# A change to a kernel

A Trainium2 kernel in raw Bass. Each change is traced through the code before it is run; then its result is given, and at the end why.

## The inputs

From the reference program:

~~~python
D_MODEL = 1024
BATCH = 1
SEQ = 512
DEPTH = 1
CHUNK = 64
PLE_DIM = 256
POOL_WIDTH = D_MODEL // 4
POOL_GROUPS = 4
POOL_GROUP_DIM = POOL_WIDTH // POOL_GROUPS
POOL_WINDOWS = (2, 4, 8, 16)
ATTN_HEAD_DIM = 64
ATTN_HEADS = (3 * D_MODEL // 8) // ATTN_HEAD_DIM
ATTN_WIDTH = ATTN_HEADS * ATTN_HEAD_DIM
N_PREV_CHUNKS = 8
BAND_CHUNKS = N_PREV_CHUNKS + 1
REL_CLIP = 128
SSM_WIDTH = D_MODEL - POOL_WIDTH - ATTN_WIDTH
SSM_GROUP_DIM = 16
SSM_GROUPS = SSM_WIDTH // SSM_GROUP_DIM
SSM_STATE = 64
MIX_WIDTH = POOL_WIDTH + ATTN_WIDTH + SSM_WIDTH
IN_PROJ_WIDTH = POOL_WIDTH + 3 * ATTN_WIDTH + SSM_WIDTH
N_EXPERTS = 16
N_EXPERT_GROUPS = 4
EXPERTS_PER_GROUP = N_EXPERTS // N_EXPERT_GROUPS
TOP_K = 2
D_EXPERT = D_MODEL // 4
DN_ALPHA = (2 * DEPTH) ** 0.25
DN_BETA = (8 * DEPTH) ** -0.25
NORM_EPS = 1e-5
kernel_name = 'hybrid_pool_chunkattn_s5_grouped_moe'
~~~

The reference program's inputs, by name, type and shape:

~~~text
x: float32 [1, 512, 1024]
p: float32 [1, 1, 512, 256]
w_in: float32 [1, 1024, 1792]
w_out: float32 [1, 1024, 1024]
w_pool: float32 [1, 4, 64, 64]
pool_scale: float32 [1, 256]
rel_bias: float32 [1, 6, 257]
ssm_a_re: float32 [1, 24, 64]
ssm_a_im: float32 [1, 24, 64]
ssm_log_dt: float32 [1, 24]
ssm_b_re: float32 [1, 24, 64, 16]
ssm_b_im: float32 [1, 24, 64, 16]
ssm_c_re: float32 [1, 24, 16, 64]
ssm_c_im: float32 [1, 24, 16, 64]
ssm_d: float32 [1, 384]
w_glu: float32 [1, 384, 384]
b_glu: float32 [1, 384]
g_pool: float32 [1, 256]
g_attn: float32 [1, 384]
g_ssm: float32 [1, 384]
ln1_g: float32 [1, 1024]
ln1_b: float32 [1, 1024]
ln2_g: float32 [1, 1024]
ln2_b: float32 [1, 1024]
w_router: float32 [1024, 16]
router_bias: float32 [16]
w_exp_gate: float32 [1, 16, 1024, 256]
w_exp_up: float32 [1, 16, 1024, 256]
w_exp_down: float32 [1, 16, 256, 1024]
w_ple_gate: float32 [1, 1024, 1024]
w_ple_proj: float32 [1, 256, 1024]
~~~

## The kernel

This version passes the check below. Parts that the changes do not touch are left out, as marked.

~~~python
from contextlib import ExitStack
import numpy as np
import concourse.bass as bass
from concourse import mybir
F32 = mybir.dt.float32
F32R = mybir.dt.float32r
I32 = mybir.dt.int32
ALU = mybir.AluOpType
ACT = mybir.ActivationFunctionType
AX = mybir.AxisListType
P = 128
D = 1024
T = 512
NT = T // P
KD = D // P
POOL_W, ATT_W, SSM_W = 256, 384, 384
IN_W = POOL_W + 3 * ATT_W + SSM_W
HEADS, HD = 6, 64
# ... lines 19 to 21 left out
NC = T // CH
Q = G // 2
NE, DE = 16, 256
# ... lines 25 to 30 left out
KS = 6
CAP = P
OVER = 7
SLOT_TILES = NE + OVER
PAD = 4096
# ... lines 36 to 63 left out
            {0: (4, 0), 2: (4, 128), 3: (5, 0), 1: (3, 256)})
# ... lines 65 to 70 stand in the diff
PT_BANKS = (0, 6, 3)
PT_UNITS = [((0,), 0, 512), ((1, 3), 512, 512), ((2,), 1024, 256)]
def trunk(nc, io, out):
    with ExitStack() as ctx:
        def sb(name, shape, dt=F32):
            return ctx.enter_context(nc.sbuf_tensor(name, shape, dt))
# ... lines 77 to 79 left out
        RA = sb("region_a", [P, 14336])
        RB = sb("region_b", [P, 8192])
        RC = sb("region_c", [P, 9600])
        RE = sb("region_e", [P, 4096])
        RF = sb("region_f", [P, 4096])
        RG = sb("region_g", [P, 4096])
        RH = sb("region_h", [P, 7680])
        ident = sb("ident", [P, P])
        ones = sb("ones", [P, P])
# ... lines 89 to 94 stand in the diff
        ln_rs = sb("ln_rs", [P, NT, 2])
        att_mx = sb("att_mx", [P, HEADS, NT])
# ... lines 97 to 124 left out
        w_pg = RC[:, 0:8192].rearrange("p (k n) -> p k n", k=KD)
        rt = RC[:, 8192:9600]
        act_e = RC[:, 6144:7680].rearrange("p (r s n) -> p r s n", r=2, s=3)
        xT = RE[:, :].rearrange("p (k t) -> p k t", k=KD)
        hdT = RE[:, :].rearrange("p (k t) -> p k t", k=KD)
        hg = RE[:, :].rearrange("p (r n) -> p r n", r=4)
# ... lines 131 to 133 left out
        xh = RF[:, :].rearrange("p (t d) -> p t d", t=NT)
        qT = RG[:, 0:1536].rearrange("p (m t) -> p m t", m=3)
# ... lines 136 to 142 stand in the diff
        uT = RH[:, 0:1536].rearrange("p (m t) -> p m t", m=3)
        uch = RH[:, 1536:3072].rearrange("p (g c) -> p g c", g=G)
# ... lines 145 to 151 left out
        lng = RH[:, 3072:4096]
        lnb = RH[:, 4096:5120]
# ... lines 154 to 169 stand in the diff
        x_lo = over("tokens_lower", KS * P, H0 + 4 * 4096)
        act_hi = [over(f"act_upper{r}", DE, C0 + 4 * (6144 + 768 * r + 512)) for r in range(2)]
        act_lo = [over(f"act_lower{r}", DE, C0 + 4 * (7680 + DE * r)) for r in range(2)]
        bank = [ctx.enter_context(nc.psum_tensor(f"bank{i}", [P, 512], F32)) for i in range(8)]
        def dram(name, shape, dt=F32):
            return nc.dram_tensor(name, shape, dt, kind="Internal").ap()
# ... lines 176 to 196 stand in the diff
        wgt = sb("wgt", [P, 2, NT])
        S = {n: sem(n) for n in (
# ... lines 199 to 201 left out
            "kern_in kern_done rot_ready xrot_done "
# ... lines 203 to 214 stand in the diff
        eu_v = io["w_exp_up"].rearrange("e (p k) n -> e p (k n)", k=KD)
        ed_v = io["w_exp_down"].rearrange("e (p k) n -> e p (k n)", k=2)
        @block.sync
        def _(sp):
            def load(dst, src, signal):
                sp.dma_start(dst, src).then_inc(S[signal], 16)
# ... lines 221 to 227 left out
            load(w_k, w_in_v[:, :, POOL_W + ATT_W:POOL_W + 2 * ATT_W], "wqk_in")
            load(w_up, w_in_v[:, :, 0:POOL_W], "wup_in")
# ... lines 230 to 235 stand in the diff
            sp.wait_ge(S["pe_x"], 1)
            load(rcnt, io["rcnt"], "rc_in")
# ... lines 238 to 255 left out
            load(xh, io["x"].rearrange("(t p) d -> p t d", p=P), "xh_in")
# ... lines 257 to 264 stand in the diff
            load(lnb, io["ln"][1:2, :].partition_broadcast(P), "ln_in")
            sp.wait_ge(S["sq_added"], 5)
            def load_expert(b, e, first=False):
# ... lines 268 to 281 stand in the diff
            load(lnb2, io["ln"][3:4, :].partition_broadcast(P), "ln2_in")
            for e in range(NE - 4):
                sp.wait_ge(S["pe_gu"], e + 1)
                sp.dma_start(ebuf[e % 4][:, 0:2048], eg_v[e + 4]).then_inc(S[f"e_in{e % 4}"], 16)
                sp.dma_start(ebuf[e % 4][:, 2048:4096], eu_v[e + 4]).then_inc(S[f"e_in{e % 4}"], 16)
                if e >= 1:
                    sp.wait_ge(S["pe_dn"], e)
# ... lines 289 to 297 stand in the diff
                        e = sp.value_load(over_i[0:1, bass.ds(o + 1, 1)], min_val=0, max_val=NE - 1)
                        sp.wait_ge(S["o_col"], o + 1)
                        sp.dma_start(ebuf[0][:, 0:2048], eg_v[bass.ds(e, 1)].rearrange("o p n -> p (o n)")).then_inc(S["o_in"], 16)
                        sp.dma_start(ebuf[0][:, 2048:4096], eu_v[bass.ds(e, 1)].rearrange("o p n -> p (o n)")).then_inc(S["o_in"], 16)
                        sp.dma_start(ebuf[0][:, 4096:6144], ed_v[bass.ds(e, 1)].rearrange("o p n -> p (o n)")).then_inc(S["o_in"], 16)
# ... lines 303 to 312 stand in the diff
            sp.wait_ge(S["out_st"], 16 * NT)
        @block.gpsimd
        def _(gp):
            n = [0]
            def link(ins):
                n[0] += 1
                ins.then_inc(S["gp_step"], 1)
                gp.wait_ge(S["gp_step"], n[0])
# ... lines 321 to 323 left out
            link(g.affine_select(out=ident[:], in_=ident[:], compare_op=ALU.not_equal, fill=1.0, base=0,
                                 pattern=[[-1, P]], channel_multiplier=1))
# ... lines 326 to 334 stand in the diff
            gp.wait_ge(S["const_set"], 1)
# ... lines 336 to 342 stand in the diff
            link(g.memset(rot[:, 1, :, 0:1], 0.0))
# ... lines 344 to 382 left out
            g.tensor_tensor(a, a, plT, ALU.subtract).then_inc(S["pool_ready"], 1)
            def add_squares(i, group, r):
                gp.wait_ge(S["sq_done"], (2, 3, 5, 7, 8)[i])
                g.tensor_tensor(ssum[group], ssum[group], sq2[:, r, :], ALU.add).then_inc(S["sq_added"], 1)
# ... lines 387 to 393 left out
            add_squares(1, 1, 1)
# ... lines 395 to 431 stand in the diff
            with gp.If(n_over > 0):
                with gp.Fori(0, OVER) as o:
# ... lines 434 to 443 stand in the diff
        @block.scalar
        def _(ac):
            a = nc.scalar
            n = [0]
            def link(ins):
                n[0] += 1
                ins.then_inc(S["act_step"], 1)
                ac.wait_ge(S["act_step"], n[0])
# ... lines 452 to 535 left out
            def y_copy(m):
                ac.wait_ge(S["pe_y"], m + 1)
                a.activation(y_ch[:, 8 * m:8 * m + 8, :], bank[Y_BANKS[m]][:].rearrange("p (g c) -> p g c", g=8),
                             ACT.Copy).then_inc(S["y_evac"], 1)
# ... lines 540 to 573 left out
            a.activation(sq2[:, 0, :], bank[PM_BANKS[1]][:], ACT.Square, scale=vec[:, V_PS + 1:V_PS + 2]).then_inc(S["sq_done"], 1)
            pv_copy(0, ssum[2])
            ac.wait_ge(S["sq_added"], 2)
# ... lines 577 to 582 stand in the diff
                             scale=[1.0 / POOL_W, 1.0 / SSM_W, 1.0 / ATT_W][g]).then_inc(S["rms_sqrt"], 1)
            def hT_copy(t):
                for u in range(2):
# ... lines 586 to 591 stand in the diff
                    ac.wait_ge(S["ple_done"], k - 1)
                elif k == 0:
                    ac.wait_ge(S["sq_added"], 5)
                a.activation(ple_t[:, (k % 2) * 512:(k % 2) * 512 + 512], bank[PG_AT[k % 2]][:], ACT.Sigmoid).then_inc(S["ple_sig"], 1)
            for t in range(NT):
                ac.wait_ge(S["z_ready"], t + 1)
# ... lines 598 to 608 stand in the diff
                a.activation(hgT[:, r, 0:2, :], bank[B_TOK[0]][:, 0:2 * P].rearrange("p (k s) -> p k s", k=2), ACT.Copy)
                a.activation(x_hi[r][:, 0:2 * P], bank[B_TOK[0]][:, 2 * P:4 * P], ACT.Copy).then_inc(S["hgT_evac"], 1)
                a.activation(x_hi[r][:, 2 * P:6 * P], bank[B_TOK[1]][:], ACT.Copy).then_inc(S["hgT_evac"], 1)
            def gate_up_upper(b, loads):
                ac.wait_ge(S[f"e_in{b}"], 48 * loads)
                for c in range(KS // 2):
                    at = (KD - KS + 2 * c) * DE
                    a.activation(gu_hi[:].rearrange("p (u n) -> p u n", u=2)[:, :, 2 * c * DE:2 * (c + 1) * DE],
# ... lines 617 to 632 stand in the diff
                b = e % 4
                ac.wait_ge(S["pe_dn"], e + 1)
# ... lines 635 to 650 stand in the diff
# ... lines 651 to 676 left out
        def _(pe):
# ... lines 678 to 856 left out
            def turn_h(t):
                pe.wait_ge(S["h_ready"], t + 1)
                for u in range(2):
                    if t:
                        pe.wait_ge(S["hT_evac"], 2 * t - 1 + u)
                    elif u == 0:
                        pe.wait_ge(S["rms_sqrt"], 3)
# ... lines 864 to 911 stand in the diff
# ... lines 912 to 938 left out
            def turn_act(r):
# ... lines 940 to 952 stand in the diff
                for half in range(2):
                    for k in range(2):
                        last = mm(bank[B_DN[half]][:], act_e[:, r, 2, k * P:(k + 1) * P], w[:, k, half * 512:half * 512 + 512],
                                  start=(k == 0), stop=(k == 1))
                return last
# ... lines 958 to 960 left out
            def expert(e, b, loads, first=False, last=False):
# ... lines 962 to 969 left out
                if not first:
# ... lines 971 to 973 left out
                    else:
                        pe.wait_ge(S["ye_evac"], 2 * e - 2)
                    pe.wait_ge(S["dn_lo_set"], e)
# ... lines 977 to 985 stand in the diff
                for b in range(4):
                    expert(4 * blk + b, b, blk + 1)
# ... lines 988 to 997 stand in the diff
                        pe.wait_ge(S["o_hg"], 16 * (o + 1))
# ... lines 999 to 1007 left out
        def _(dv):
# ... lines 1009 to 1011 left out
            def link(ins):
                n[0] += 1
                ins.then_inc(S["dve_step"], 1)
                dv.wait_ge(S["dve_step"], n[0])
# ... lines 1016 to 1178 left out
            for m in range(3):
                dv.wait_ge(S["glu_sig"], m + 1)
# ... lines 1181 to 1186 stand in the diff
            def normalise_rows(t, signal, sqrt_signal, count):
                link(v.reciprocal(ln_rs[:, t, 1:2], ln_rs[:, t, 0:1]))
# ... lines 1189 to 1194 stand in the diff
                    dv.wait_ge(S["pe_wo"], 2 * t + half_ + 1)
                    cols = slice(half_ * 512, half_ * 512 + 512)
# ... lines 1197 to 1200 left out
                    last.then_inc(S["wo_read"], 1)
                    dv.wait_ge(S["wo_read"], 2 * t + half_ + 1)
                    link(v.bn_stats(ln_st[:, t, 6 * half_:6 * half_ + 6], xh[:, t, cols]))
# ... lines 1204 to 1209 stand in the diff
                dv.wait_ge(S["pe_pp"], k + 1)
                if half_ == 0:
                    dv.wait_ge(S["pe_hT"], 2 * t + 2)
                    dv.wait_ge(S[f"h_out{t}"], 16)
                cols = slice(half_ * 512, half_ * 512 + 512)
# ... lines 1215 to 1221 stand in the diff
            b_s = view(1).rearrange("p (t e) -> p t e", t=NT)
            pairs = rt[:, 128:128 + NT * EG * 6].rearrange("p (t g c) -> p t g c", t=NT, g=EG)
# ... lines 1224 to 1228 left out
            wsum = rt[:, 280:284]
            msk = view(5).rearrange("p (t e) -> p t e", t=NT)
            tie = view(6).rearrange("p (t e) -> p t e", t=NT)
            sel = [view(7).rearrange("p (t e) -> p t e", t=NT), view(8).rearrange("p (t e) -> p t e", t=NT)]
# ... lines 1233 to 1240 stand in the diff
            link(tt(pairs[:, :, :, 0:3], bg[:, :, :, 0:3], bg[:, :, :, 1:4], ALU.add))
# ... lines 1242 to 1265 left out
                    link(tt(msk, msk, tie, ALU.add))
# ... lines 1267 to 1274 stand in the diff
            link(v.tensor_copy(cnt, bank[B_COUNT][:, NT * NE:(NT + 1) * NE]))
# ... lines 1276 to 1296 left out
            ov = rt[:, 960:968]
            link(tt(le, cum.unsqueeze(1).broadcast_to([P, OVER, NE]), io_o[:].unsqueeze(2).broadcast_to([P, OVER, NE]), ALU.is_le))
# ... lines 1299 to 1310 stand in the diff
                if not isinstance(e, int) or e >= 2:
                    dv.wait_ge(S["pe_aT"], e - 1)
                tt(act_e[:, r, 1, :], act_e[:, r, 0, :], bank[B_GU[r]][:, DE:2 * DE], ALU.mult).then_inc(S["a_ready"], 1)
            def gate_up_lower(e, b):
# ... lines 1315 to 1321 left out
                for c in range(KS // 2):
                    dv.wait_ge(S["gu_hi_set"], KS // 2 * e + c + 1)
                    at = (KD - KS + 2 * c) * DE
# ... lines 1325 to 1330 left out
            def step(e, b, last=False):
                gate_times_up(e, b % 2)
# ... lines 1333 to 1339 stand in the diff
                for b in range(4):
                    step(4 * blk + b, b)
            for e in range(NE - 4, NE):
# ... lines 1343 to 1370 stand in the diff
                link(v.reciprocal(ln_rs[:, t, 1:2], ln_rs[:, t, 0:1]))
                tt(ln_mv[:, t, 0:1], ln_mv[:, t, 0:1], ln_rs[:, t, 1:2], ALU.mult).then_inc(S["rs2_ready"], 1)
# ... lines 1373 to 1429 left out
    io = {k: nc.dram_tensor("in_" + k, v.shape, mybir.dt.from_np(v.dtype), kind="ExternalInput").ap() for k, v in arrays.items()}
# ... lines 1431 to 1434 left out
~~~

## The check

Each version is built for the chip and then run in the instruction-level simulator with its race detector on. The run must end, and the outputs must be finite and agree with the reference within bounds. A version can fail by a data race, a semaphore race, a deadlock, NaN or inf, wrong values, a read of memory that it has not written, or a refusal by the build. The simulator fills memory that was never written with NaN and refuses most reads of bytes that still belong to an earlier tile. The race detector takes semaphore waits and drains, with what follows from them, as order. Queue order serves between TensorE's matmuls and transposes, except in the row-tile case below; on another engine it does not order a compute instruction's write after an earlier compute instruction's read, whatever the distance. It also counts as data races, when nothing orders them, two engines on one PSUM bank and 32-partition quadrant, reads included; two matmuls from different row tiles of one tiling mode into one bank and quadrant; and two Pool instructions in which different Q7 cores both read or both write the same 16 partitions, the cores being counted from each operand's start partition. A wait on an engine's compute instruction covers its earlier compute instructions. Most reads of SBUF or PSUM bytes last written under another tensor's name are refused, padding included.

## Change 1, to the kernel above

~~~diff
--- before.py
+++ after.py
@@ -65,6 +65,7 @@
 MIX_AT = ((0, 1), (5, 6, 7), (2, 3, 4))
 WO_AT = ((2, 1, 6), (7, 0, 3))
 PG_AT, PP_AT = (2, 7), (1, 0)
+PG_ORDER = (0, 1, 2, 4, 5, 6, 7, 3)
 B_ROUTER, B_COUNT = 6, 3
 B_TOK, B_GU, B_ACT, B_DN = (4, 5), (3, 6), (7, 0), (1, 2)
 PT_AT = {0: 0, 1: 512, 3: 896, 2: 1024}
@@ -89,6 +90,7 @@
         tri = sb("tri", [P, P])
         vec = sb("vec", [P, VEC_COLS])
         w_rt = sb("w_rt", [P, KD, NE])
+        fold = sb("fold", [P, NE])
         w_pl = sb("w_pl", [P, 2, P])
         ln_st = sb("ln_st", [P, NT, 12])
         ln_mv = sb("ln_mv", [P, NT, 2])
@@ -136,7 +138,7 @@
         kT = RG[:, 1536:3072].rearrange("p (m t) -> p m t", m=3)
         plT = RG[:, 3072:4096].rearrange("p (m t) -> p m t", m=2)
         probT = [home.rearrange("p (r n) -> p r n", r=2) for home in (RG[:, 0:2560], RA[:, 0:2560], RA[:, 2560:5120])]
-        ssum = [RG[:, 3072:3584], RG[:, 3584:4096], RA[:, 13440:13952]]
+        ssum = [RG[:, 3072:3584], RG[:, 3584:4096], RG[:, 2560:3072]]
         hT = RG[:, :].rearrange("p (k t) -> p k t", k=KD)
         hgT = RG[:, 0:2048].rearrange("p (r k s) -> p r k s", r=2, k=KD)
         y_e = [RG[:, 2048:3072], RG[:, 3072:4096], RB[:, 6144:7168], RB[:, 7168:8192]]
@@ -154,16 +156,23 @@
         lng2 = RH[:, 5120:6144]
         lnb2 = RH[:, 6144:7168]
         ple_t = RH[:, 5120:6144]
-        rtT = RH[0:NE, 6144:6144 + T]
+        rtT = RH[:, 6144:6144 + T]
         sq2 = RA[:, 9216:10240].rearrange("p (r n) -> p r n", r=2)
-        ebuf = [RA[:, 0:6144], RA[:, 6144:12288], RB[:, 0:6144], RC[:, 0:6144]]
+        ebuf = [RA[:, 0:6144], RB[:, 0:6144], RA[:, 6144:12288], RC[:, 0:6144]]
         A0, C0, H0 = start, start + 4 * (14336 + 8192), start + 4 * (14336 + 8192 + 9600 + 3 * 4096)
         G0 = H0 - 4 * 4096
         def over(name, cols, at):
             return nc.alloc_sbuf_tensor_at(name, [P, cols], F32R, offset=at)
         dn_hi = over("down_upper", 2048, A0 + 4 * 12288)
-        E0 = [A0, A0 + 4 * 6144, A0 + 4 * 14336, C0]
+        B0, R0 = A0 + 4 * 14336, C0 + 4 * 9600
+        E0 = [A0, B0, A0 + 4 * 6144, C0]
+        pg_hi = over("ple_gate_upper", KD * D, A0 + 4 * 6144)
+        pg_lo = over("ple_gate_lower", KD * D, C0)
+        H_AT = (A0 + 4 * 4096, R0, R0 + 4 * 2048, B0 + 4 * 6144)
+        h_hi = [over(f"hidden_upper{t}", D, H_AT[t]) for t in range(NT)]
+        h_lo = [over(f"hidden_lower{t}", D, H_AT[t] + 4 * D) for t in range(NT)]
         gu_lo = [over(f"gate_up_lower{b}", 2 * KD * DE, E0[b]) for b in range(4)]
+        dn_hi_last = over("down_upper_last", 2048, A0)
         dn_lo = [over(f"down_lower{b}", 2 * D, E0[b] + 4 * 4096) for b in range(4)]
         gu_hi = over("gate_up_upper", KS * 2 * DE, H0)
         x_hi = [over(f"tokens_upper{r}", KS * P, G0 + 4 * (1024 * r + (KD - KS) * P)) for r in range(2)]
@@ -176,21 +185,24 @@
         u_d = dram("u_scratch", (CH, SSM_W, NC))
         y_d = dram("y_scratch", (CH, SSM_W, NC))
         h_d = dram("h_scratch", (T, D))
-        inv_d = dram("slot_scratch", (SLOT_TILES * P, 1), I32)
-        ye_d = dram("expert_scratch", (2 * T, D))
+        inv_d = dram("slot_scratch", (SLOT_TILES * P, 2), I32)
+        ye_d = dram("expert_scratch", (T, D))
         dt_, expo, ang, turns, angr, sinf, sinh = (
             sm[:, lo:lo + w] for lo, w in ((0, 36), (36, 48), (84, 48), (132, 48), (180, 48), (228, 48), (276, 48)))
         u8 = sm[:, 324:348].rearrange("p (r q) -> p r q", r=2)
         mag8 = sm[:, 348:360]
         r_s = rt[:, 0:NT * NE]
-        r_sel = rt[:, 1024:1024 + NT * NE].rearrange("p (t e) -> p t e", t=NT)
+        r_sel = rt[:, 1024:1024 + (NT + 1) * NE].rearrange("p (t e) -> p t e", t=NT + 1)
         eps_t = sb("eps_t", [P, 1])
         io_t = sb("io_t", [P, 2 * NT], I32)
-        pad_t = sb("pad_t", [P, SLOT_TILES], I32)
+        pad_t = sb("pad_t", [P, 2 * SLOT_TILES], I32)
         slot_i = sb("slot_i", [P, 2 * NT], I32)
-        inv_t = sb("inv_t", [P, SLOT_TILES], I32)
-        tok_t = sb("tok_t", [P, SLOT_TILES], I32)
-        cur_t = sb("cur_t", [P, 2], I32)
+        pair_i = RH[:, 7168:7168 + 4 * NT].bitcast(I32).rearrange("p (t o) -> p t o", o=2)
+        inv_i = RH[:, 7200:7200 + 2 * SLOT_TILES].bitcast(I32).rearrange("p (e o) -> p e o", o=2)
+        pair_w = RH[:, 7168:7168 + 4 * NT].rearrange("p (t k o) -> p t k o", k=2, o=2)
+        inv_w = RH[:, 7200:7200 + 2 * SLOT_TILES].rearrange("p (e o) -> p e o", o=2)
+        cur_t = sb("cur_t", [P, 1], I32)
+        cur_w = sb("cur_w", [P, 1])
         over_i = sb("over_i", [1, 8], I32)
         e_off = sb("e_off", [P, NE])
         io_o = sb("io_o", [P, OVER])
@@ -203,12 +215,12 @@
             "u_out u_back m0_in s_ready s_moved y_evac y_out y_back yin_ready gelu_done glu_sig ssm_done "
             "pool_ready pool_mixed pe_u pe_qk pe_pool pe_v pe_bxT pe_kern pe_x pe_s pe_pt pe_pv pe_pm pe_y "
             "pe_glu s_read s_max p_exp p_norm pt_evac pv_evac sq_done sq_added pe_sq rms_sqrt x_scaled wo_read pe_wo "
-            "ang trig rt_by_token sel_ready gu_hi_set gu_lo_set z_ready ln_sqrt h_ready pe_hT hT_evac h_out0 h_out1 h_out2 h_out3 pe_rt sig_rt pe_cnt slots_ready inv_set inv_put "
-            "inv_back tok_ready pe_pg pe_pp ple_sig ple_done "
+            "ang trig rt_by_token sel_ready gu_hi_set gu_lo_set z_ready ln_sqrt h_ready pe_hT hT_evac h_out0 h_out1 h_out2 h_out3 pe_rt sig_rt pe_cnt slots_ready inv_put "
+            "inv_back over_ready ye_zero ple_hi_set ple_lo_set pe_pg pe_pp ple_sig ple_done "
             "e_in0 e_in1 e_in2 e_in3 hg_in0 hg_in1 hg_in2 hg_in3 ye_out0 ye_out1 ye_out2 ye_out3 pe_hgT hgT_evac pe_gu silu_done a_ready "
-            "pe_aT aT_evac pe_dn ye_evac moe_done "
+            "pe_aT aT_evac pe_dn ye_evac ye_last moe_done "
             "o_col o_in o_hg o_t o_te o_gu o_si o_a o_at o_ae o_dn o_ye o_out o_round aT_hi dn_hi_set dn_lo_set "
-            "yk0_in0 yk0_in1 yk0_in2 yk0_in3 yk1_in0 yk1_in1 yk1_in2 yk1_in3 z2_ready ln2_sqrt ln2_in rs2_ready var2_done xhat_done o_dve out_st").split()}
+            "y_in0 y_in1 y_in2 y_in3 z2_ready ln2_sqrt ln2_in rs2_ready var2_done xhat_done o_dve out_st").split()}
         block = ctx.enter_context(nc.Block())
         w_in_v = io["w_in"].rearrange("(p k) n -> p k n", k=KD)
         eg_v = io["w_exp_gate"].rearrange("e (p k) n -> e p (k n)", k=KD)
@@ -230,6 +242,9 @@
             load(rbias, io["rel_tab"], "rb_in")
             load(w_v, w_in_v[:, :, POOL_W + 2 * ATT_W:POOL_W + 3 * ATT_W], "wv_in")
             sp.wait_ge(S["const_set"], 1)
+            for t in range(NT):
+                sp.dma_start(ye_d[t * P:(t + 1) * P, :], RH[:, 3072:3072 + D]).then_inc(S["ye_zero"], 16)
+            sp.wait_ge(S["ye_zero"], 16 * NT)
             sp.wait_ge(S["kern_done"], 6)
             for j in range(CH):
                 sp.dma_start(m0[GD * j:GD * (j + 1), :, j:CH, :], kern[:, :, 0:CH - j, :]).then_inc(S["m0_in"], 16)
@@ -257,8 +272,12 @@
             sp.wait_ge(S["yin_ready"], 3)
             load(w_pp, io["w_ple_proj"].rearrange("(k p) n -> p k n", p=P), "wpp_in")
             load(pT, io["pT"].rearrange("(k p) t -> p k t", p=P), "wpp_in")
+            w_pg_v = io["w_ple_gate"].rearrange("(p k) n -> p k n", k=KD)
+            load(w_pg[:, 0:3], w_pg_v[:, 0:3], "wpg_in")
+            sp.wait_ge(S["pool_ready"], 1)
+            load(w_pg[:, 5:8], w_pg_v[:, 5:8], "wpg_in")
             sp.wait_ge(S["pe_pm"], 2)
-            load(w_pg, io["w_ple_gate"].rearrange("(p k) n -> p k n", k=KD), "wpg_in")
+            load(w_pg[:, 3:5], w_pg_v[:, 3:5], "wpg_in")
             sp.wait_ge(S["ssm_done"], 6)
             sp.wait_ge(S["sq_done"], 8)
             load(lng, io["ln"][0:1, :].partition_broadcast(P), "ln_in")
@@ -268,14 +287,17 @@
                 sp.dma_start(ebuf[b][:, 0:2048], eg_v[e]).then_inc(S[f"e_in{b}"], 16)
                 sp.dma_start(ebuf[b][:, 2048:4096], eu_v[e]).then_inc(S[f"e_in{b}"], 16)
                 sp.dma_start(ebuf[b][:, 4096:6144], ed_v[e]).then_inc(S[f"e_in{b}"], 16)
-            load_expert(0, 0)
-            load_expert(1, 1)
+            sp.dma_start(ebuf[0][:, 0:2048], eg_v[0]).then_inc(S["e_in0"], 16)
+            sp.dma_start(ebuf[0][:, 2048:4096], eu_v[0]).then_inc(S["e_in0"], 16)
             for t in range(NT):
                 sp.wait_ge(S["h_ready"], t + 1)
                 sp.dma_start(h_d[t * P:(t + 1) * P, :], xh[:, t, :]).then_inc(S[f"h_out{t}"], 16)
             sp.wait_ge(S["pe_wo"], 2 * NT)
+            load_expert(1, 1)
+            sp.wait_ge(S["pe_pg"], 2)
+            sp.dma_start(ebuf[0][:, 4096:6144], ed_v[0]).then_inc(S["e_in0"], 16)
+            sp.wait_ge(S["pe_pg"], 2 * NT)
             load_expert(2, 2)
-            sp.wait_ge(S["pe_pg"], 2 * NT)
             load_expert(3, 3)
             sp.wait_ge(S["ple_done"], 2 * NT)
             load(lng2, io["ln"][2:3, :].partition_broadcast(P), "ln2_in")
@@ -289,9 +311,9 @@
                     sp.dma_start(ebuf[(e - 1) % 4][:, 4096:6144], ed_v[e + 3]).then_inc(S[f"e_in{(e - 1) % 4}"], 16)
             sp.wait_ge(S["pe_dn"], NE - 4)
             sp.dma_start(ebuf[3][:, 4096:6144], ed_v[NE - 1]).then_inc(S["e_in3"], 16)
-            sp.wait_ge(S["tok_ready"], 1)
+            sp.wait_ge(S["over_ready"], 1)
             n_over = sp.value_load(over_i[0:1, 0:1], min_val=0, max_val=OVER)
-            sp.wait_ge(S["pe_dn"], NE)
+            sp.wait_ge(S["pe_dn"], NE + 1)
             with sp.If(n_over > 0):
                 with sp.Fori(0, OVER) as o:
                     with sp.If(o < n_over):
@@ -303,10 +325,8 @@
                         sp.wait_ge(S["o_out"], 16 * (o + 1))
                         sp.sem_inc(S["o_round"], 1)
             sp.wait_ge(S["moe_done"], 1)
-            yv = ye_d.rearrange("(t p k) d -> t k p d", p=P, k=2)
             for t in range(NT):
-                for k in range(2):
-                    sp.dma_start(RA[:, (2 * t + k) * D:(2 * t + k + 1) * D], yv[t, k]).then_inc(S[f"yk{k}_in{t}"], 16)
+                sp.dma_start(RA[:, t * D:(t + 1) * D], ye_d[t * P:(t + 1) * P, :]).then_inc(S[f"y_in{t}"], 16)
             for i, t in enumerate((0, 1, 2, 3)):
                 sp.wait_ge(S["o_dve"], i + 1)
                 sp.dma_start(out[t * P:(t + 1) * P, :], xh[:, t, :]).then_inc(S["out_st"], 16)
@@ -326,9 +346,12 @@
             link(g.affine_select(out=tri[:], in_=ones[:], compare_op=ALU.is_gt, fill=0.0, base=0,
                                  pattern=[[1, P]], channel_multiplier=-1))
             link(g.memset(w_pl[:], 0.0))
+            link(g.tensor_tensor(fold[:], ident[:, 0:NE], ident[:, 32:32 + NE], ALU.add))
+            link(g.tensor_tensor(fold[:], fold[:], ident[:, 64:64 + NE], ALU.add))
+            link(g.tensor_tensor(fold[:], fold[:], ident[:, 96:96 + NE], ALU.add))
             link(g.memset(m0, 0.0))
-            link(g.iota(io_t[:].rearrange("p (t k) -> p t k", k=2), pattern=[[2 * P, NT], [1, 2]], base=0, channel_multiplier=2))
-            link(g.iota(pad_t[:], pattern=[[0, SLOT_TILES]], base=PAD, channel_multiplier=0))
+            link(g.iota(io_t[:].rearrange("p (t k) -> p t k", k=2), pattern=[[P, NT], [0, 2]], base=0, channel_multiplier=1))
+            link(g.iota(pad_t[:], pattern=[[0, 2 * SLOT_TILES]], base=PAD, channel_multiplier=0))
             link(g.iota(e_off[:], pattern=[[CAP, NE]], base=0, channel_multiplier=0, allow_small_or_imprecise_dtypes=True))
             g.iota(io_o[:], pattern=[[1, OVER]], base=0, channel_multiplier=0,
                    allow_small_or_imprecise_dtypes=True).then_inc(S["const_set"], 1)
@@ -336,7 +359,7 @@
             for i in range(4):
                 h, m = i % 2, i // 2
                 gp.dma_start(w_pl[64 * h:64 * h + 64, m, 64 * h:64 * h + 64], io["w_pool"][i]).then_inc(S["wpl_in"], 16)
-            gp.dma_start(inv_d.rearrange("(p c) o -> p (c o)", p=P), pad_t[:]).then_inc(S["inv_set"], 16)
+            gp.dma_start(inv_d.rearrange("(p c) o -> p (c o)", p=P), pad_t[:]).then_inc(S["inv_put"], 16)
             gp.wait_ge(S["bx_ready"], 1)
             tmp_g = decay
             link(g.memset(rot[:, 0, :, 0:1], 1.0))
@@ -395,37 +418,44 @@
             add_squares(2, 0, 0)
             add_squares(3, 2, 1)
             add_squares(4, 2, 0)
-            gp.wait_ge(S["pe_wo"], 2 * NT)
-            link(g.memset(RE[:, :], 0.0))
             gp.wait_ge(S["slots_ready"], 1)
-            gp.wait_ge(S["inv_set"], 16)
+            gp.wait_ge(S["inv_put"], 16)
             for i in range(NT):
                 for k in range(2):
                     gp.indirect_dma_start(
                         out=inv_d, out_offset=bass.IndirectOffsetOnAxis(ap=slot_i[:, 2 * i + k:2 * i + k + 1], axis=0),
-                        in_=io_t[:, 2 * i + k:2 * i + k + 1], in_offset=None,
+                        in_=pair_i[:, 2 * i + k, :], in_offset=None,
                         bounds_check=SLOT_TILES * P - 1, oob_is_err=False).then_inc(S["inv_put"], 16)
-            gp.wait_ge(S["inv_put"], 16 * 2 * NT)
-            gp.dma_start(inv_t[:], inv_d.rearrange("(c p) o -> p (c o)", p=P), allow_slow_non_contiguous=True).then_inc(S["inv_back"], 16)
+            gp.wait_ge(S["inv_put"], 16 * (2 * NT + 1))
+            gp.dma_start(inv_i, inv_d.rearrange("(c p) o -> p c o", p=P), allow_slow_non_contiguous=True).then_inc(S["inv_back"], 16)
             def gather(dst, idx, signal):
                 gp.indirect_dma_start(out=dst, out_offset=None, in_=h_d,
                                       in_offset=bass.IndirectOffsetOnAxis(ap=idx, axis=0),
                                       bounds_check=T - 1, oob_is_err=False).then_inc(S[signal], 16)
             def scatter(idx, src, signal):
                 gp.indirect_dma_start(out=ye_d, out_offset=bass.IndirectOffsetOnAxis(ap=idx, axis=0),
-                                      in_=src, in_offset=None,
-                                      bounds_check=2 * T - 1, oob_is_err=False).then_inc(S[signal], 16)
-            gp.wait_ge(S["tok_ready"], 1)
+                                      in_=src, in_offset=None, compute_op=ALU.add,
+                                      bounds_check=T - 1, oob_is_err=False).then_inc(S[signal], 16)
+            gp.wait_ge(S["over_ready"], 1)
+            gp.wait_ge(S["inv_back"], 16)
+            gp.wait_ge(S["ye_zero"], 16 * NT)
             for t in range(NT):
                 gp.wait_ge(S[f"h_out{t}"], 16)
             for e in range(4):
-                gather(hg[:, e, :], tok_t[:, e:e + 1], f"hg_in{e}")
+                gp.wait_ge(S["pe_pg"], 4 if e < 2 else 6)
+                gather(hg[:, e, :], inv_i[:, e, 0:1], f"hg_in{e}")
             for e in range(NE):
                 if e + 4 < NE:
                     gp.wait_ge(S["pe_hgT"], e + 1)
-                    gather(hg[:, e % 4, :], tok_t[:, e + 4:e + 5], f"hg_in{e % 4}")
-                gp.wait_ge(S["ye_evac"], 2 * e + 2)
-                scatter(inv_t[:, e:e + 1], y_e[e % 4], f"ye_out{e % 4}")
+                    gather(hg[:, e % 4, :], inv_i[:, e + 4, 0:1], f"hg_in{e % 4}")
+                if e == NE - 1:
+                    gp.wait_ge(S["ye_last"], 1)
+                    gp.wait_ge(S["ye_evac"], 2 * e + 1)
+                else:
+                    gp.wait_ge(S["ye_evac"], 2 * e + 2)
+                if e >= 1:
+                    gp.wait_ge(S[f"ye_out{(e - 1) % 4}"], 16 * ((e - 1) // 4 + 1))
+                scatter(inv_i[:, e, 0:1], y_e[e % 4], f"ye_out{e % 4}")
             n_over = gp.value_load(over_i[0:1, 0:1], min_val=0, max_val=OVER)
             for b in range(4):
                 gp.wait_ge(S[f"ye_out{b}"], 16 * NE // 4)
@@ -434,10 +464,10 @@
                     with gp.If(o < n_over):
                         gp.wait_ge(S["o_col"], o + 1)
                         gp.sem_inc(S["o_round"], 1)
-                        gather(hg[:, 0, :], cur_t[:, 0:1], "o_hg")
+                        gather(hg[:, 0, :], cur_t[:], "o_hg")
                         gp.wait_ge(S["o_ye"], 2 * o + 2)
                         gp.sem_inc(S["o_round"], 1)
-                        scatter(cur_t[:, 1:2], y_e[0], "o_out")
+                        scatter(cur_t[:], y_e[0], "o_out")
                         gp.wait_ge(S["o_out"], 16 * (o + 1))
                         gp.sem_inc(S["o_round"], 1)
             gp.sem_inc(S["moe_done"], 1)
@@ -577,6 +607,11 @@
             pv_copy(1, sq2[:, 1, :])
             ac.wait_ge(S["sq_added"], 3)
             pv_copy(2, sq2[:, 0, :])
+            ac.wait_ge(S["wpg_in"], 48)
+            for k in PG_ORDER:
+                if k == PG_ORDER[-1]:
+                    ac.wait_ge(S["sq_added"], 5)
+                a.activation(pg_hi[:, k * D:(k + 1) * D], w_pg[:, k, :], ACT.Copy).then_inc(S["ple_hi_set"], 1)
             ac.wait_ge(S["pe_sq"], 1)
             for g in range(3):
                 a.activation(rms_r[:, g, :], bank[4][:, g * NT:(g + 1) * NT], ACT.Sqrt, bias=eps_t[:],
@@ -586,6 +621,9 @@
                     ac.wait_ge(S["pe_hT"], 2 * t + u + 1)
                     a.activation(hT[:, 4 * u:4 * u + 4, t * P:(t + 1) * P], bank[4 + u][:].rearrange("p (k t) -> p k t", k=4),
                                  ACT.Copy).then_inc(S["hT_evac"], 1)
+            def hidden_upper(t):
+                ac.wait_ge(S["hT_evac"], 2 * t + 2)
+                a.activation(h_hi[t][:].rearrange("p (k t) -> p k t", k=KD), hT[:, :, t * P:(t + 1) * P], ACT.Copy).then_inc(S["ple_hi_set"], 1)
             def ple_gate(k):
                 ac.wait_ge(S["pe_pg"], k + 1)
                 if k >= 2:
@@ -598,11 +636,19 @@
                 a.activation(ln_rs[:, t, 0:1], ln_mv[:, t, 1:2], ACT.Sqrt, bias=eps_t[:]).then_inc(S["ln_sqrt"], 1)
                 if t >= 1:
                     hT_copy(t - 1)
+                if t == 1:
+                    hidden_upper(0)
+            ac.wait_ge(S["pe_wo"], 2 * NT)
+            hidden_upper(1)
+            hidden_upper(2)
             ple_gate(0)
             hT_copy(NT - 1)
+            hidden_upper(3)
             ac.wait_ge(S["pe_rt"], 1)
-            a.activation(rtT, bank[B_ROUTER][0:NE, :], ACT.Sigmoid).then_inc(S["sig_rt"], 1)
-            for k in range(1, 2 * NT):
+            a.activation(rtT, bank[B_ROUTER][:], ACT.Copy).then_inc(S["sig_rt"], 1)
+            ac.wait_ge(S["rt_by_token"], 1)
+            a.activation(r_s, bank[B_COUNT][:, 0:NT * NE], ACT.Sigmoid).then_inc(S["sig_rt"], 1)
+            for k in range(1, 2 * NT - 1):
                 ple_gate(k)
             def hgT_copy(e, r):
                 ac.wait_ge(S["pe_hgT"], e + 1)
@@ -617,16 +663,19 @@
                                  ebuf[b][:, 0:4096].rearrange("p (u n) -> p u n", u=2)[:, :, at:at + 2 * DE], ACT.Copy).then_inc(S["gu_hi_set"], 1)
             def expert(e, b, loads, last=False):
                 r = b % 2
+                if last:
+                    ac.wait_ge(S[f"e_in{b}"], 48 * loads)
+                    ac.wait_ge(S["pe_dn"], NE - 3)
+                    a.activation(dn_hi_last[:], ebuf[b][:, 4096:6144], ACT.Copy).then_inc(S["dn_hi_set"], 1)
                 ac.wait_ge(S["pe_gu"], e + 1)
                 a.activation(act_e[:, r, 0, :], bank[B_GU[r]][:, 0:DE], ACT.Silu).then_inc(S["silu_done"], 1)
                 if not last:
                     hgT_copy(e + 1, 1 - r)
                     gate_up_upper((b + 1) % 4, loads if b < 3 else loads + 1)
                 ac.wait_ge(S["pe_aT"], e + 1)
+                a.activation(act_hi[r][:], bank[B_ACT[r]][:, 0:DE], ACT.Copy).then_inc(S["aT_hi"], 1)
                 if last:
-                    a.activation(act_e[:, r, 2, :], bank[B_ACT[r]][:, 0:DE], ACT.Copy).then_inc(S["aT_hi"], 1)
                     return
-                a.activation(act_hi[r][:], bank[B_ACT[r]][:, 0:DE], ACT.Copy).then_inc(S["aT_hi"], 1)
                 ac.wait_ge(S[f"e_in{b}"], 48 * loads)
                 a.activation(dn_hi[:], ebuf[b][:, 4096:6144], ACT.Copy).then_inc(S["dn_hi_set"], 1)
             def y_copy(e, halves):
@@ -635,16 +684,20 @@
                 if e >= 4:
                     ac.wait_ge(S[f"ye_out{b}"], 16 * (e // 4))
                 for half in halves:
-                    a.activation(y_e[b][:, half * 512:half * 512 + 512], bank[B_DN[half]][:], ACT.Copy).then_inc(S["ye_evac"], 1)
-            ac.wait_ge(S["pe_pg"], 2 * NT)
+                    a.activation(y_e[b][:, half * 512:half * 512 + 512], bank[B_DN[half]][:], ACT.Copy,
+                                 scale=inv_w[:, e, 1:2]).then_inc(S["ye_evac"], 1)
+            ac.wait_ge(S["ple_lo_set"], KD + NT)
             hgT_copy(0, 0)
-            ac.wait_ge(S["ple_done"], 2 * NT)
+            ac.wait_ge(S["pe_pp"], 2 * NT)
             gate_up_upper(0, 1)
+            ple_gate(2 * NT - 1)
             for e in range(NE):
                 expert(e, e % 4, e // 4 + 1, last=(e == NE - 1))
                 if e >= 1:
                     y_copy(e - 1, (0, 1))
-            y_copy(NE - 1, (1,))
+            ac.wait_ge(S["pe_dn"], NE + 1)
+            ac.wait_ge(S["ye_out3"], 16 * (NE // 4 - 1))
+            a.activation(y_e[3][:, 512:1024], bank[B_TOK[1]][:], ACT.Copy, scale=inv_w[:, NE - 1, 1:2]).then_inc(S["ye_evac"], 1)
             n_over = ac.value_load(over_i[0:1, 0:1], min_val=0, max_val=OVER)
             with ac.If(n_over > 0):
                 with ac.Fori(0, OVER) as o:
@@ -864,48 +917,64 @@
                     for i in range(4):
                         last = nc.tensor.transpose(bank[4 + u][:, i * P:(i + 1) * P], xh[:, t, 4 * u + i:D:KD], ident[:])
                     last.then_inc(S["pe_hT"], 1)
-            def ple(k):
+            def ple_gate(k):
+                t, half = k // 2, k % 2
+                if k >= 2:
+                    pe.wait_ge(S["ple_done"], k - 1)
+                else:
+                    pe.wait_ge(S["wo_read"], 2 * NT - 1 + k)
+                if half == 0:
+                    pe.wait_ge(S["ple_lo_set"], KD + t + 1)
+                for c in range(KD):
+                    w = slice(c * D + half * 512, c * D + half * 512 + 512)
+                    x = slice(c * P, (c + 1) * P)
+                    mm(bank[PG_AT[k % 2]][:], h_hi[t][:, x], pg_hi[:, w], start=(c == 0), stop=False)
+                    mm(bank[PG_AT[k % 2]][:], h_hi[t][:, x], pg_lo[:, w], start=False, stop=False)
+                    last = mm(bank[PG_AT[k % 2]][:], h_lo[t][:, x], pg_hi[:, w], start=False, stop=(c == KD - 1))
+                last.then_inc(S["pe_pg"], 1)
+            def ple_proj(k):
                 t, half = k // 2, k % 2
                 if k >= 2:
                     pe.wait_ge(S["ple_done"], k - 1)
                 else:
                     pe.wait_ge(S["wo_read"], 2 * NT - 1 + k)
                 cols = slice(half * 512, half * 512 + 512)
-                for c in range(KD):
-                    last = mm(bank[PG_AT[k % 2]][:], hT[:, c, t * P:(t + 1) * P], w_pg[:, c, cols], start=(c == 0), stop=(c == KD - 1))
-                last.then_inc(S["pe_pg"], 1)
                 for c in range(2):
                     last = mm(bank[PP_AT[k % 2]][:], pT[:, c, t * P:(t + 1) * P], w_pp[:, c, cols], start=(c == 0), stop=(c == 1))
                 last.then_inc(S["pe_pp"], 1)
             for t in range(1, NT):
                 out_proj(t)
                 turn_h(t - 1)
-            pe.wait_ge(S["wpg_in"], 16)
             pe.wait_ge(S["wpp_in"], 32)
-            pe.wait_ge(S["hT_evac"], 2)
-            ple(0)
+            ple_gate(0)
+            ple_proj(0)
             turn_h(NT - 1)
+            ple_proj(1)
             pe.wait_ge(S["hT_evac"], 2 * NT)
             pe.wait_ge(S["small_in"], 32)
             for k in range(KD):
-                last = mm(bank[B_ROUTER][0:NE, :], w_rt[:, k, :], hT[:, k, :], start=(k == 0), stop=(k == KD - 1))
+                at = 32 * (k % 4)
+                last = mm(bank[B_ROUTER][at:at + NE, :], w_rt[:, k, :], hT[:, k, :], start=(k < 4), stop=(k >= 4), tile_position=(0, at))
             last.then_inc(S["pe_rt"], 1)
-            ple(1)
+            ple_proj(2)
             pe.wait_ge(S["sig_rt"], 1)
             for t in range(NT):
-                last = nc.tensor.transpose(bank[B_COUNT][:, t * NE:(t + 1) * NE], rtT[:, t * P:(t + 1) * P], ident[0:NE, 0:NE])
+                last = mm(bank[B_COUNT][:, t * NE:(t + 1) * NE], rtT[:, t * P:(t + 1) * P], fold[:], start=True, stop=True)
             last.then_inc(S["rt_by_token"], 1)
-            ple(2)
-            ple(3)
+            ple_gate(1)
+            ple_gate(2)
             pe.wait_ge(S["sel_ready"], 1)
-            for t in range(NT):
-                for s in range(t + 1):
-                    mm(bank[B_COUNT][:, t * NE:(t + 1) * NE], (tri if s == t else ones)[:], r_sel[:, s, :], start=(s == 0), stop=(s == t))
-            for s in range(NT):
-                last = mm(bank[B_COUNT][:, NT * NE:(NT + 1) * NE], ones[:], r_sel[:, s, :], start=(s == 0), stop=(s == NT - 1))
+            mm(bank[B_COUNT][:, 0:(NT + 1) * NE].rearrange("p (t e) -> p t e", t=NT + 1), tri[:], r_sel, start=True, stop=False)
+            for s in range(1, NT + 1):
+                last = mm(bank[B_COUNT][:, s * NE:(NT + 1) * NE].rearrange("p (t e) -> p t e", t=NT + 1 - s), ones[:], r_sel[:, 0:NT + 1 - s, :],
+                          start=False, stop=(s == NT))
             last.then_inc(S["pe_cnt"], 1)
-            for k in range(4, 2 * NT):
-                ple(k)
+            ple_gate(3)
+            ple_proj(3)
+            for k in range(4, 2 * NT - 1):
+                ple_gate(k)
+                ple_proj(k)
+            ple_proj(2 * NT - 1)
             def turn_tokens(r):
                 for k in range(KD):
                     last = nc.tensor.transpose(bank[B_TOK[k // 4]][:, (k % 4) * P:(k % 4 + 1) * P], hg[:, r, k:D:KD], ident[:])
@@ -940,13 +1009,17 @@
                 for k in range(2):
                     last = nc.tensor.transpose(bank[B_ACT[r]][:, k * P:(k + 1) * P], act_e[:, r, 1, k:DE:2], ident[:])
                 return last
-            def down_split(b, r):
-                w_hi, w_lo = dn_hi, dn_lo[b]
+            def down_split(b, r, w_hi=dn_hi, banks=B_DN, signal=None):
+                w_lo = dn_lo[b]
                 for half in range(2):
-                    terms = [(k, x, w) for k in range(2) for x, w in ((act_hi, w_hi), (act_hi, w_lo), (act_lo, w_hi))]
+                    terms = [(k, x, w) for x, w in ((act_hi, w_hi), (act_hi, w_lo), (act_lo, w_hi)) for k in range(2)]
                     for i, (k, x, w) in enumerate(terms):
-                        last = mm(bank[B_DN[half]][:], x[r][:, k * P:(k + 1) * P], w[:, k * D + half * 512:k * D + half * 512 + 512],
+                        if signal is not None and half == 0 and i == 4:
+                            pe.wait_ge(S["aT_evac"], NE)
+                        last = mm(bank[banks[half]][:], x[r][:, k * P:(k + 1) * P], w[:, k * D + half * 512:k * D + half * 512 + 512],
                                   start=(i == 0), stop=(i == len(terms) - 1))
+                    if signal is not None:
+                        last.then_inc(S[signal], 1)
                 return last
             def down(b, r):
                 w = ebuf[b][:, 4096:6144].rearrange("p (k n) -> p k n", k=2)
@@ -977,9 +1050,8 @@
                     down_split((b - 1) % 4, 1 - r).then_inc(S["pe_dn"], 1)
                 pe.wait_ge(S["a_ready"], e + 1)
                 turn_act(r).then_inc(S["pe_aT"], 1)
-            pe.wait_ge(S["pe_pg"], 2 * NT)
             tokens_of(0, 1)
-            pe.wait_ge(S["ple_done"], 2 * NT)
+            ple_gate(2 * NT - 1)
             for e in range(4):
                 expert(e, e, 1, first=(e == 0))
             with pe.Fori(1, NE // 4 - 1) as blk:
@@ -988,10 +1060,11 @@
             for e in range(NE - 4, NE):
                 expert(e, e % 4, NE // 4, last=(e == NE - 1))
             pe.wait_ge(S["aT_hi"], NE)
-            pe.wait_ge(S["ye_evac"], 2 * NE - 2)
-            down(3, 1).then_inc(S["pe_dn"], 1)
+            pe.wait_ge(S["dn_lo_set"], NE)
+            down_split(3, 1, dn_hi_last, B_TOK, "pe_dn")
             n_over = pe.value_load(over_i[0:1, 0:1], min_val=0, max_val=OVER)
-            pe.wait_ge(S["ye_evac"], 2 * NE)
+            pe.wait_ge(S["ye_evac"], 2 * NE - 1)
+            pe.wait_ge(S["ye_last"], 1)
             with pe.If(n_over > 0):
                 with pe.Fori(0, OVER) as o:
                     with pe.If(o < n_over):
@@ -1181,6 +1254,9 @@
                 tt(sgl[:, m, :], geluT[:, m, :], sgl[:, m, :], ALU.mult).then_inc(S["ssm_done"], 1)
                 dv.wait_ge(S["ssm_done"], 2 * m + 1)
                 ts(hdT[:, 5 + m, :], sgl[:, m, :], vec[:, V_GAIN + 5 + m:V_GAIN + 6 + m], None, ALU.mult).then_inc(S["ssm_done"], 1)
+            for i, k in enumerate(PG_ORDER):
+                dv.wait_ge(S["ple_hi_set"], i + 1)
+                tt(pg_lo[:, k * D:(k + 1) * D], w_pg[:, k, :], pg_hi[:, k * D:(k + 1) * D], ALU.subtract).then_inc(S["ple_lo_set"], 1)
             dv.wait_ge(S["rms_sqrt"], 3)
             link(v.reciprocal(rms_r[:], rms_r[:]))
             dv.wait_ge(S["ln_in"], 32)
@@ -1189,6 +1265,10 @@
                 link(ts(xh[:, t, :], xh[:, t, :], ln_mv[:, t, 0:1], ln_rs[:, t, 1:2], ALU.subtract, ALU.mult))
                 link(tt(xh[:, t, :], xh[:, t, :], lng, ALU.mult))
                 tt(xh[:, t, :], xh[:, t, :], lnb, ALU.add).then_inc(S[signal], 1)
+            def hidden_lower(t):
+                dv.wait_ge(S["ple_hi_set"], KD + t + 1)
+                tt(h_lo[t][:].rearrange("p (k t) -> p k t", k=KD), hT[:, :, t * P:(t + 1) * P],
+                   h_hi[t][:].rearrange("p (k t) -> p k t", k=KD), ALU.subtract).then_inc(S["ple_lo_set"], 1)
             for t in range(NT):
                 dv.wait_ge(S["x_scaled"], t + 1)
                 for half_ in range(2):
@@ -1204,6 +1284,9 @@
                 v.bn_aggr(ln_mv[:, t, :], ln_st[:, t, :]).then_inc(S["z_ready"], 1)
                 dv.wait_ge(S["ln_sqrt"], t + 1)
                 normalise_rows(t, "h_ready", "ln_sqrt", t + 1)
+                if t == 1:
+                    hidden_lower(0)
+            hidden_lower(1)
             def ple_sum(k):
                 t, half_ = k // 2, k % 2
                 dv.wait_ge(S["ple_sig"], k + 1)
@@ -1215,7 +1298,6 @@
                 link(tt(ple_t[:, cols], ple_t[:, cols], bank[PP_AT[k % 2]][:], ALU.mult))
                 stt(xh[:, t, cols], xh[:, t, cols], ALPHA, ple_t[:, cols], ALU.mult, ALU.add).then_inc(S["ple_done"], 1)
             ple_sum(0)
-            ple_sum(1)
             W3 = [P, NT, NE]
             def view(k, n_=NT * NE):
                 return rt[:, 64 * k:64 * k + n_]
@@ -1233,8 +1315,7 @@
             slot = view(9).rearrange("p (t e) -> p t e", t=NT)
             low = view(10).rearrange("p (t e) -> p t e", t=NT)
             tc = view(11).rearrange("p (t e) -> p t e", t=NT)
-            dv.wait_ge(S["rt_by_token"], 1)
-            link(v.tensor_copy(r_s, bank[B_COUNT][:, 0:NT * NE]))
+            dv.wait_ge(S["sig_rt"], 2)
             s_v = r_s.rearrange("p (t e) -> p t e", t=NT)
             link(tt(b_s, s_v, vec[:, V_RB:V_RB + NE].unsqueeze(1).broadcast_to(W3), ALU.add))
             bg = view(1).rearrange("p (t g c) -> p t g c", t=NT, g=EG)
@@ -1267,8 +1348,12 @@
             link(tt(wsum, wgt[:, 0, :], wgt[:, 1, :], ALU.add))
             link(v.reciprocal(wsum, wsum))
             for k in range(2):
-                link(tt(wgt[:, k, :], wgt[:, k, :], wsum, ALU.mult))
-            tt(r_sel, sel[0], sel[1], ALU.add).then_inc(S["sel_ready"], 1)
+                link(tt(pair_w[:, :, k, 1], wgt[:, k, :], wsum, ALU.mult))
+            link(v.tensor_copy(pair_i[:, :, 0], io_t[:]))
+            link(v.memset(r_sel[:, NT, :], 0.0))
+            tt(r_sel[:, 0:NT, :], sel[0], sel[1], ALU.add).then_inc(S["sel_ready"], 1)
+            ple_sum(1)
+            hidden_lower(2)
             ple_sum(2)
             dv.wait_ge(S["pe_cnt"], 1)
             cnt, more, cum, base = (rt[:, 768 + 16 * k:784 + 16 * k] for k in range(4))
@@ -1299,12 +1384,11 @@
             link(v.tensor_reduce(ov[:, 1:8], le, AX.X, ALU.add))
             link(v.tensor_copy(ov[:, 0:1], cum[:, NE - 1:NE]))
             link(ts(ov[:, 1:8], ov[:, 1:8], float(NE - 1), None, ALU.min))
-            link(v.tensor_copy(over_i[:], ov[0:1, :]))
+            v.tensor_copy(over_i[:], ov[0:1, :]).then_inc(S["over_ready"], 1)
+            hidden_lower(3)
             ple_sum(3)
             ple_sum(4)
-            dv.wait_ge(S["inv_back"], 16)
-            ts(tok_t[:], inv_t[:], 1, None, ALU.arith_shift_right).then_inc(S["tok_ready"], 1)
-            for k in range(5, 2 * NT):
+            for k in range(5, 2 * NT - 1):
                 ple_sum(k)
             def gate_times_up(e, r):
                 dv.wait_ge(S["silu_done"], e + 1)
@@ -1333,7 +1417,13 @@
                 if not last:
                     gate_up_lower(e + 1, (b + 1) % 4)
                     lower_parts(e, b)
+                else:
+                    dv.wait_ge(S["dn_hi_set"], NE)
+                    tt(dn_lo[b][:], ebuf[b][:, 4096:6144], dn_hi_last[:], ALU.subtract).then_inc(S["dn_lo_set"], 1)
+                    dv.wait_ge(S["aT_hi"], NE)
+                    tt(act_lo[b % 2][:], bank[B_ACT[b % 2]][:, 0:DE], act_hi[b % 2][:], ALU.subtract).then_inc(S["aT_evac"], 1)
             gate_up_lower(0, 0)
+            ple_sum(2 * NT - 1)
             for e in range(4):
                 step(e, e)
             with dv.Fori(1, NE // 4 - 1) as blk:
@@ -1343,28 +1433,25 @@
                 step(e, e % 4, last=(e == NE - 1))
             dv.wait_ge(S["pe_dn"], NE)
             dv.wait_ge(S["ye_out3"], 16 * (NE // 4 - 1))
-            v.tensor_copy(y_e[3][:, 0:512], bank[B_DN[0]][:]).then_inc(S["ye_evac"], 1)
+            ts(y_e[3][:, 0:512], bank[B_TOK[0]][:], inv_w[:, NE - 1, 1:2], None, ALU.mult).then_inc(S["ye_last"], 1)
             n_over = dv.value_load(over_i[0:1, 0:1], min_val=0, max_val=OVER)
             dv.wait_ge(S["ye_out0"], 16 * NE // 4)
             with dv.If(n_over > 0):
                 with dv.Fori(0, OVER) as o:
                     with dv.If(o < n_over):
-                        v.tensor_copy(cur_t[:, 0:1], tok_t[:, bass.ds(o + NE, 1)])
-                        v.tensor_copy(cur_t[:, 1:2], inv_t[:, bass.ds(o + NE, 1)]).then_inc(S["o_col"], 1)
+                        v.tensor_copy(cur_t[:], inv_i[:, bass.ds(o + NE, 1), 0])
+                        v.tensor_copy(cur_w[:], inv_w[:, bass.ds(o + NE, 1), 1]).then_inc(S["o_col"], 1)
                         dv.wait_ge(S["o_si"], o + 1)
                         tt(act_e[:, 0, 1, :], act_e[:, 0, 0, :], bank[B_GU[0]][:, DE:2 * DE], ALU.mult).then_inc(S["o_a"], 1)
                         dv.wait_ge(S["o_dn"], o + 1)
-                        v.tensor_copy(y_e[0][:, 0:512], bank[B_DN[0]][:]).then_inc(S["o_ye"], 1)
-                        v.tensor_copy(y_e[0][:, 512:1024], bank[B_DN[1]][:]).then_inc(S["o_ye"], 1)
+                        ts(y_e[0][:, 0:512], bank[B_DN[0]][:], cur_w[:], None, ALU.mult).then_inc(S["o_ye"], 1)
+                        ts(y_e[0][:, 512:1024], bank[B_DN[1]][:], cur_w[:], None, ALU.mult).then_inc(S["o_ye"], 1)
                         dv.wait_ge(S["o_out"], 16 * (o + 1))
                         dv.sem_inc(S["o_round"], 1)
             dv.wait_ge(S["ln2_in"], 32)
             def combine(t):
-                for k in range(2):
-                    dv.wait_ge(S[f"yk{k}_in{t}"], 16)
-                    yk = RA[:, (2 * t + k) * D:(2 * t + k + 1) * D]
-                    link(stt(xh[:, t, :], yk, wgt[:, k, t:t + 1], xh[:, t, :], ALU.mult, ALU.add,
-                             accum_out=ln_st[:, t, 0:1] if k == 1 else None))
+                dv.wait_ge(S[f"y_in{t}"], 16)
+                link(stt(xh[:, t, :], RA[:, t * D:(t + 1) * D], 1.0, xh[:, t, :], ALU.mult, ALU.add, accum_out=ln_st[:, t, 0:1]))
                 ts(ln_mv[:, t, 0:1], ln_st[:, t, 0:1], -1.0 / D, None, ALU.mult).then_inc(S["z2_ready"], 1)
             def scale_rows(t):
                 dv.wait_ge(S["ln2_sqrt"], t + 1)
~~~

### Trace

1. Hunks in order.
 - `PG_ORDER`, `fold`: chunk order; a new [P,16] tile.
 - `ssum[2]` moves to RG 2560:3072. `rtT` takes 128 partitions. `ebuf[1]` and `ebuf[2]` trade places.
 - New overlays: `pg_hi` (RA 6144:14336), `pg_lo` (RC 0:8192), `h_hi`/`h_lo` (RA 4096:6144, RE 0:2048, RE 2048:4096, RB 6144:8192), `dn_hi_last` (RA 0:2048).
 - `inv_d` gains a weight column; `ye_d` shrinks to T rows, zeroed and accumulated into. `pair_*` and `inv_*` live in RH 7168:7246.
 - Sync: split gate loads, reordered expert loads, one y load per tile.
 - Pool: `fold`, iotas, adding scatters, `memset(RE)` removed, gathers gated by `pe_pg`.
 - Scalar, Tensor, Vector: split PLE gate, four-column-tile router, merged count matmuls, split last down projection, weights applied in `y_copy`.

2. Gate split in place. `pg_hi` chunk 3 covers RA 6144+3072 = 9216 to 10240, exactly `sq2`. `PG_ORDER` puts 3 last, behind `ac.wait_ge(S["sq_added"], 5)`. `pg_lo` chunk k overwrites `w_pg` chunk k after reading it in the same instruction. The data arrives by `wpg_in` 48, carried to Vector through `ple_hi_set`. What else lived in RA 6144:14336 is in lines left out.

3. Does the first PLE gate deadlock? PE `ple_gate(0)` needs `ple_lo_set` 9: eight chunks plus `hidden_lower(0)`. That waits `ple_hi_set` 9 from `hidden_upper(0)` at t=1, which waits `hT_evac` 2, set by `hT_copy(0)` just before it. PE's `turn_h(0)` follows `out_proj(1)`. No cycle. Middle trip: `ple_gate(4)` needs 11, so `hidden_lower(2)`, issued after `ple_sum(1)`, whose gate (1) precedes the count on PE. Last: `ple_gate(7)` needs `ple_done` 6, and `ple_sum(5)` precedes `gate_up_lower(0, 0)`. Scalar waits `pe_pp` 8; PE issues `ple_proj(7)` before `tokens_of`. The order drains.

4. Router. Chunks k=0..3 start and k=4..7 stop at partitions 0, 32, 64, 96 of bank 6; these are column tiles on separate quadrants, and the zero region is per quadrant. The copy reads all 128 partitions; rows 16-31 and their like hold finite `out_proj` output, since `WO_AT` includes bank 6. `fold` has zero in those rows, so sum and transpose come out right. Bank 6 and bank 3 are free by `wo_read` 7 and 8, awaited in `ple_gate(0)` and `ple_proj(1)`.

5. Count. The tri matmul covers 80 columns with `r_sel` blocks 0..3 and a zero block 4. Trip s=1 adds ones·sel[0..3] to blocks 1..4; s=4 adds sel[0] to block 4. Block t receives tri·sel[t] plus all earlier tiles, and block 4 receives the total. One start clears the bits once, so accumulation is sound. Scalar's read of bank 3 precedes through `sig_rt` 2 and `sel_ready`.

6. Slot list. `inv_put` is 16 after the padding store, then eight scatters make 144 = 16*(2*NT+1). Rows are disjoint. Padding rows keep 4096 in both words. `inv_w` reads that as a tiny finite float, and those rows exceed `bounds_check=T - 1`, so their scatter is dropped.

7. Adding scatters. The Trainium skill's DMA page warns that an accumulate reads its destination and writes later, so overlapping ones lose data. Scatter e waits `ye_out{(e-1)%4}` to 16*((e-1)//4+1): e=1 waits ye_out0 16, e=5 waits ye_out0 32, e=15 waits ye_out2 64. A token occurs once per expert. Zeroing is awaited by `ye_zero` 64. Closed.

8. Overlaid `h_hi` lifetimes. RE 0:2048 holds token tile 1, used by gates 2 and 3; `pe_pg` 4 precedes gathers 0 and 1. RE 2048:4096 holds tile 2; `pe_pg` 6 precedes gathers 2 and 3. The order of overwrites is covered.

9. But do those gathers overwrite every byte? Each slot tile has 128 rows; 512 tokens with TOP_K 2 give 1024 pairs over 16 experts, 64 on average. All 16 tiles cannot be full (2048 rows against 1024 pairs). Unfilled rows carry index 4096, and the gather has `bounds_check=T - 1, oob_is_err=False`, so those rows receive no data.

10. Who last wrote those rows? Before, `link(g.memset(RE[:, :], 0.0))` under `region_e`. That line is removed. Now RE 0:1024 was last written as `hidden_upper1`, 1024:2048 as `hidden_lower1`, 2048:3072 as `hidden_upper2`, 3072:4096 as `hidden_lower2`: the whole of RE, all 128 partitions. `hg` is `RE[:, :]`, named `region_e`.

11. Who reads them? `turn_tokens(r)` transposes `hg[:, r, k:D:KD]` over all 128 partitions. For expert 0 the empty rows of `hg[:, 0, :]` still belong to `hidden_upper1`. The check refuses most reads of bytes last written under another name, padding included. No later write to RE appears between `hidden_lower(2)` and the gathers. Dropped results do not help if the read itself is refused. One doubt: whether the simulator counts an indirect gather as writing its entire destination; the Trainium skill does not say.

12. Correction to step 9's reach: expert 0 alone might be full, but the buffers of experts 0-3 would all have to be full to avoid the read, and later gathers reuse the four buffers. An average of 64 makes a partly filled tile near certain at the first experts.

13. Last expert. `dn_hi_last` over RA 0:2048 follows `pe_dn` 13, expert 12's down projection, so `ebuf[0]` is spent. `dn_hi_set` and `dn_lo_set` total 16. `down_split` goes to banks 4 and 5, giving `pe_dn` 16 and 17; `ye_evac` totals 31 and `ye_last` 1, matching the Pool waits. `inv_back` reaches Scalar through the gather and `pe_dn`.

14. Experts 0 and 1 loads: `ebuf[0]` 0:4096 misses `h_hi[0]`/`h_lo[0]` at 4096:6144; its down part waits `pe_pg` 2. RB 6144:8192 becomes `y_e[2]`, `y_e[3]` after gate 7. Both close.

15. Weighing: waits, values and bank use hold where printed. The one open access is the read of unfilled gather rows in RE, left under `hidden_*` names by the removed memset, met at the first `turn_tokens`. The forecast is a refused read of another tensor's bytes, with a residual chance of passing if a gather claims its whole destination.

Verdict before the run: it reads memory that it has not written, or goes out of bounds (chance of passing: 33 in 100).

### Result

The version passed the check. It also gave the right result on a Trainium2 chip.

## Why change 1 passed

A near version read memory that it had not written, or went out of bounds:

~~~text
RuntimeError: Attempt to read data for sbuf tensor pair_bits_77 (id: 59) accessed memory that's potentially conflicting with
  - region_h (line 77, 
~~~

From that version to this one:

~~~diff
--- before.py
+++ after.py
@@ -198,6 +198,6 @@
         pad_t = sb("pad_t", [P, 2 * SLOT_TILES], I32)
         slot_i = sb("slot_i", [P, 2 * NT], I32)
-        pair_i = nc.alloc_sbuf_tensor_at("pair_bits", [P, 2 * NT, 2], I32, offset=H0 + 4 * 7168)
-        inv_i = nc.alloc_sbuf_tensor_at("slot_bits", [P, SLOT_TILES, 2], I32, offset=H0 + 4 * 7200)
+        pair_i = RH[:, 7168:7168 + 4 * NT].bitcast(I32).rearrange("p (t o) -> p t o", o=2)
+        inv_i = RH[:, 7200:7200 + 2 * SLOT_TILES].bitcast(I32).rearrange("p (e o) -> p e o", o=2)
         pair_w = RH[:, 7168:7168 + 4 * NT].rearrange("p (t k o) -> p t k o", k=2, o=2)
         inv_w = RH[:, 7200:7200 + 2 * SLOT_TILES].rearrange("p (e o) -> p e o", o=2)
@@ -428,5 +428,5 @@
                         bounds_check=SLOT_TILES * P - 1, oob_is_err=False).then_inc(S["inv_put"], 16)
             gp.wait_ge(S["inv_put"], 16 * (2 * NT + 1))
-            gp.dma_start(inv_i[:], inv_d.rearrange("(c p) o -> p c o", p=P), allow_slow_non_contiguous=True).then_inc(S["inv_back"], 16)
+            gp.dma_start(inv_i, inv_d.rearrange("(c p) o -> p c o", p=P), allow_slow_non_contiguous=True).then_inc(S["inv_back"], 16)
             def gather(dst, idx, signal):
                 gp.indirect_dma_start(out=dst, out_offset=None, in_=h_d,
~~~

The likeliest break is the packed index and weight list in region RH, where one set of bytes is used as I32 and as F32. Vector writes the weight word with `link(tt(pair_w[:, :, k, 1], wgt[:, k, :], wsum, ALU.mult))` and the token word through `pair_i[:, :, 0]`. Pool then sends both with `in_=pair_i[:, 2 * i + k, :]`. Coming back, the DMA fills `inv_i`, and Scalar reads `scale=inv_w[:, e, 1:2]`.

The line that keeps it right is `pair_i = RH[:, 7168:7168 + 4 * NT].bitcast(I32)...`, with its twin for `inv_i`: both dtypes are views of one tensor, `region_h`. In the near version `pair_i` was a separate tensor, `pair_bits`, at the same address. Its weight words had been written as `region_h`, so a read under `pair_bits` was refused. The message names both tensors; that the read is the scatter's source is likely. The same split would have met `inv_w` next (not run).

The deciding rule, that most reads of bytes last written under another name are refused, is the check's; the message shows it. The separate run on the chip gave the right result.

The trace in hindsight. Steps 11 and 12 went wrong. They assumed that an `indirect_dma_start` with `oob_is_err=False` leaves its skipped rows under the old names `hidden_upper1` and so on, and step 12, which called a partly filled tile near certain, took the refused read to follow from it. Step 11 had marked the point as unknown, yet steps 12 and 15 built the forecast on it. The pass shows that the simulator did not refuse this; that the gather claims its whole destination is likely, not shown. The printed code gives no proof either way.

What it does show is that the values are harmless: the skipped rows hold finite hidden values, each slot is its own output row, and `bounds_check=T - 1` drops index 4096 on the scatter.

Step 6 went through `inv_w` for values only. No step asked under which name `pair_w`, `pair_i`, `inv_i` and `inv_w` write and read, though the `.bitcast(I32)` lines answer it. The counts in steps 3, 5, 7 and 13 hold on recount.

To carry over. Where a change packs two dtypes into the same bytes, check that writer and reader are views of one tensor, by `bitcast`, rather than overlaid allocations with separate names. An unknown about what a bounds-checked gather claims as written should not carry a forecast of failure.
